# A change to a kernel

A Trainium2 kernel in Tile for eight cores. Each change is traced through the code before it is run; then its result is given, and at the end why.

## The inputs

From the reference program:

~~~python
D_MODEL = 1024
BATCH = 1
SEQ = 512
DEPTH = 2
DIFF_HEADS = 4
DIFF_HD = 64
DIFF_W = DIFF_HEADS * 2 * DIFF_HD
MLA_HEADS = 8
MLA_NOPE = 64
MLA_ROPE = 32
MLA_V = 64
MLA_QK = MLA_NOPE + MLA_ROPE
Q_LORA = 256
KV_LORA = 128
MLA_W = MLA_HEADS * MLA_V
ROPE_THETA = 10000.0
CONV_W = 512
CONV_K = 3
N_BRANCH = 3
PEER_HEADS = 8
N_KEYS = 128
N_EXPERTS = N_KEYS * N_KEYS
PEER_DQ = 256
PEER_DK = PEER_DQ // 2
K_SUB = 16
PEER_TOPK = 16
PEER_CHUNK = 128
PLE_DIM = 256
BLOCK_Q = 128
NORM_EPS = 1e-6
NEG_INF = -1e30
IN_SPLITS = (DIFF_W, DIFF_W, DIFF_W, Q_LORA, KV_LORA, MLA_ROPE, CONV_W, CONV_W, CONV_W, N_BRANCH * D_MODEL)
D_IN = 3 * DIFF_W + Q_LORA + KV_LORA + MLA_ROPE + 3 * CONV_W + N_BRANCH * D_MODEL
kernel_name = "hybrid_diffattn_mla_shortconv_peer"
~~~

The reference program's inputs, by name, type and shape, before any split over the cores:

~~~text
x: bfloat16 [1, 512, 1024]
p: bfloat16 [2, 1, 512, 256]
g_mix: bfloat16 [2, 1024]
w_in: bfloat16 [2, 1024, 6560]
g_diff_q: bfloat16 [2, 64]
g_diff_k: bfloat16 [2, 64]
lam_q1: bfloat16 [2, 64]
lam_k1: bfloat16 [2, 64]
lam_q2: bfloat16 [2, 64]
lam_k2: bfloat16 [2, 64]
g_diff_sub: bfloat16 [2, 128]
g_cq: bfloat16 [2, 256]
w_uq: bfloat16 [2, 256, 768]
g_ckv: bfloat16 [2, 128]
w_ukv: bfloat16 [2, 128, 1024]
g_mla_q: bfloat16 [2, 96]
g_mla_k: bfloat16 [2, 96]
conv_w: bfloat16 [2, 3, 512]
w_br_diff: bfloat16 [2, 512, 1024]
w_br_mla: bfloat16 [2, 512, 1024]
w_br_conv: bfloat16 [2, 512, 1024]
w_out: bfloat16 [2, 1024, 1024]
g_ffn: bfloat16 [2, 1024]
w_query: bfloat16 [2, 1024, 2048]
sub_keys: bfloat16 [2, 2, 8, 128, 128]
u_experts: bfloat16 [2, 16384, 1024]
v_experts: bfloat16 [2, 16384, 1024]
g_ple: bfloat16 [2, 1024]
w_ple_gate: bfloat16 [2, 1024, 1024]
w_ple_proj: bfloat16 [2, 256, 1024]
~~~

## The kernel

This version passes the check below. Parts that the changes do not touch are left out, as marked.

~~~python
import math
import numpy as np
import ml_dtypes
import concourse.bass as bass
from concourse import mybir
F32 = mybir.dt.float32
BF = mybir.dt.bfloat16
FH = mybir.dt.float16
I32 = mybir.dt.int32
AF = mybir.ActivationFunctionType
ALU = mybir.AluOpType
AX = mybir.AxisListType
GRP = [list(range(8))]
CORES = ("core_a", "core_b", "hbm")
NEG = -1e30
CB2 = ("mdiag", "krs", "oblk", "o96", "o128", "iobf")
LNEXP = "natural_log_exp_and_others"
def input_shard_spec():
    m = CORES
    return {
        "x": (None, None, m),
        "g_mix": (None, m), "g_ffn": (None, m), "g_ple": (None, m),
# ... lines 23 to 30 left out
def _bf(a):
    return np.ascontiguousarray(np.asarray(a, np.float32).astype(ml_dtypes.bfloat16))
# ... lines 33 to 90 left out
def kernel(tc, ins, outs):
    nc = tc.nc
    V, S, P, T = nc.vector, nc.scalar, nc.gpsimd, nc.tensor
    TB = _tables()
# ... lines 95 to 97 left out
    MM = T.matmul
    NB = [6, 5, 3]
    UB = 5
# ... lines 101 to 107 left out
    def ps(shape=(128, 512), dt=F32):
        return pp.tile(list(shape), dt, name="mm", tag="mm")
    def pst(shape=(128, 1024), dt=BF):
        return pt.tile(list(shape), dt, name="tr", tag="tr")
    def cload(key, shape, dt=BF, src=None):
        tl = cp.tile(shape, dt, name="c_" + key)
        dq.dma_start(out=tl[:], in_=src if src is not None else dr[key][:])
        return tl
    cb1 = cload("cb1", [128, 512])
    ident = cb1[:, 0:128]
    sm8 = cb1[0:8, 128:512].rearrange("p (a n) -> p a n", a=3)
    xin = wp.tile([128, 4, 128], BF, name="xin", tag="pin", bufs=1)
    dq.dma_start(out=xin[:], in_=ins["x"][0].rearrange("(a p) d -> p a d", p=128))
    gv = cp.tile([128, 3, 2], BF, name="gv")
    for i, k in enumerate(("g_mix", "g_ffn", "g_ple")):
        dq.dma_start(out=gv[:, i, :], in_=ins[k].rearrange("l p -> p l"), allow_slow_non_contiguous=True)
    gvf = cp.tile([128, 3, 2], F32, name="gvf")
    V.tensor_copy(gvf[:], gv[:])
    ones = cp.tile([128, 128], BF, name="ones")
    V.memset(ones[:], 1.0)
    eps = cp.tile([128, 1], F32, name="eps")
    V.memset(eps[:], 1e-6)
    eps96 = cp.tile([128, 1], F32, name="eps96")
    V.memset(eps96[:], 96e-6)
    tc.keep_in_program_order(S.preload_act_table_set(LNEXP))
    x32 = hp.tile([128, 512], F32, name="x32")
    def load_a(l):
        w = {}
        win = ins["w_in"][l].rearrange("(k p) c -> p k c", p=128)
        wa = wp.tile([128, 8, 256], BF, name="wa")
        wqkv = wp.tile([128, 8, 3, 128], BF, name="wqkv")
# ... lines 139 to 142 left out
        def rest():
            for j in range(3):
                dq.dma_start(out=wqkv[:, :, j, :], in_=win[:, :, bass.ds(hid * 128 + j * 512, 128)])
            for j in (2, 3):
                dq.dma_start(out=wa[:, :, j * 64:(j + 1) * 64], in_=win[:, :, bass.ds(pid * 64 + offs[j], 64)])
        w["rest"] = rest
        return w
    def load_b0(l, w):
        wu = wp.tile([128, 4, 128], BF, name="wu")
        wkn = wp.tile([128, 2, 128], BF, name="wkn")
        wvv = wp.tile([128, 2, 64], BF, name="wvv")
# ... lines 154 to 163 left out
    def load_b(l, w):
        win = ins["w_in"][l].rearrange("(k p) c -> p k c", p=128)
        wg = wp.tile([128, 8, 3, 128], BF, name="wg")
        for b in range(3):
            dq.dma_start(out=wg[:, :, b, :], in_=win[:, :, bass.ds(pid * 128 + 3488 + b * 1024, 128)])
        w["wg"] = wg
    def load_c(l, w):
        wbd = wp.tile([128, 4, 128], BF, name="wbd")
        dq.dma_start(out=wbd[:], in_=ins["w_br_diff"][l].rearrange("(h p) d -> p h d", p=128))
        wbm = wp.tile([128, 4, 128], BF, name="wbm")
        dq.dma_start(out=wbm[:], in_=ins["w_br_mla"][l].rearrange("(p j) d -> p j d", j=4))
        wbc = wp.tile([128, 4, 128], BF, name="wbc")
        dq.dma_start(out=wbc[:], in_=ins["w_br_conv"][l].rearrange("(p j) d -> p j d", j=4))
        w["wbd"], w["wbm"], w["wbc"] = wbd, wbm, wbc
        wo = wp.tile([128, 8, 128], BF, name="wo")
        dq.dma_start(out=wo[:], in_=ins["w_out"][l].rearrange("(k p) d -> p k d", p=128))
        w["wo"] = wo
        wqy = wp.tile([128, 8, 256], BF, name="wqy")
        dq.dma_start(out=wqy[:], in_=ins["w_query"][l].rearrange("(k p) d -> p k d", p=128))
        w["wqy"] = wqy
        sk = wp.tile([128, 2, 128], BF, name="sk")
        dq.dma_start(out=sk[:], in_=ins["sub_keys"][l, :, 0].rearrange("a n d -> n a d"))
        w["sk"] = sk
    def load_ple(l, w):
        wpr = wp.tile([128, 2, 128], BF, name="wpr")
        dq.dma_start(out=wpr[:], in_=ins["w_ple_proj"][l].rearrange("(k p) d -> p k d", p=128))
        pin = wp.tile([128, 4, 256], BF, name="pin", tag="pin", bufs=1)
        dq.dma_start(out=pin[:], in_=ins["p"][l, 0].rearrange("(a p) f -> p a f", p=128))
        wpg = wp.tile([128, 8, 128], BF, name="wpg", tag="wpg", bufs=1)
        dq.dma_start(out=wpg[:], in_=ins["w_ple_gate"][l].rearrange("(k p) d -> p k d", p=128))
        w["wpg"], w["wpr"], w["pin"] = wpg, wpr, pin
    LI = [0.8 - 0.6 * math.exp(-0.3 * l) for l in range(2)]
    def load_gains():
        g8 = cp.tile([128, 2, 8], BF, name="g8")
# ... lines 198 to 208 left out
        gf = cp.tile([128, 2, 8], F32, name="gf")
        nlam = cp.tile([128, 2], F32, name="nlam")
        lq = wp.tile([128, 4, 2, 64], BF, name="lq", tag="wpg", bufs=1)
        for i, k in enumerate(("lam_q1", "lam_k1", "lam_q2", "lam_k2")):
            dq.dma_start(out=lq[:, i], in_=ins[k][:].unsqueeze(0).to_broadcast([128, 2, 64]))
        def compute():
            gains_compute(gf, g8, lq, nlam)
        return gf, nlam, compute
    def gains_compute(gf, g8, lq, nlam):
# ... lines 218 to 221 left out
        lp = hp.tile([128, 2, 2, 64], F32, name="lp", tag="prj", bufs=1)
# ... lines 223 to 225 left out
        ls = cp.tile([128, 2, 2], F32, name="ls")
        V.tensor_reduce(ls[:], lp[:], axis=AX.X, op=ALU.add)
        le = cp.tile([128, 2, 2], F32, name="le")
# ... lines 229 to 232 left out
    def load_gc():
        gc = cp.tile([64, 2, 8], BF, name="gc")
        P.memset(gc[:], 1.0)
        for l in range(2):
            dq.dma_start(out=gc[:, l, 0:4], in_=ins["g_cq"][l].rearrange("(r p) -> p r", p=64), allow_slow_non_contiguous=True)
            dq.dma_start(out=gc[:, l, 4:6], in_=ins["g_ckv"][l].rearrange("(r p) -> p r", p=64), allow_slow_non_contiguous=True)
        gcs = cp.tile([64, 2, 8], F32, name="gcs")
        P.tensor_tensor(gcs[:], gc[:], sel8.unsqueeze(1).to_broadcast([64, 2, 8]), op=ALU.mult)
        gcc = cp.tile([64, 2], F32, name="gcc")
        V.tensor_reduce(gcc[:], gcs[:], axis=AX.X, op=ALU.add)
        return gcc
    def warm(n):
        pw_ = pt.tile([128, 512], F32, name="tr", tag="tr")
        for _ in range(n):
            MM(pw_[:], lhsT=ident, rhs=cb1[:], start=True, stop=True)
    def sumsend(ap, sq, np_, nm):
        p1 = ps()
        MM(p1[0:1, :], lhsT=ones[0:np_, 0:1], rhs=sq[:], start=True, stop=True)
        ss = ap.tile([1, 2, 512], BF, name="ss_" + nm, tag="ss", bufs=1)
        S.activation(ss[:, 0], p1[0:1, :], AF.Copy)
        V.tensor_tensor(ss[:, 1], p1[0:1, :], ss[:, 0], op=ALU.subtract)
        return ss
    def summed(lhs, s8, np_):
        p2 = ps()
        for h in range(2):
            MM(p2[0:np_, :], lhsT=lhs, rhs=s8[:, h, :], start=(h == 0), stop=(h == 1))
        return p2
    def gather_norm(ap, l, which, nm, tr=False, dst=None, mid=lambda: warm(9)):
        xg = ap.tile([128, 512], FH, name="xg_" + nm, tag="b5", bufs=NB[0])
        V.tensor_scalar(xg[:], x32[:], gvf[:, which, l:l + 1], None, op0=ALU.mult)
        sq = ap.tile([128, 512], BF, name="sq_" + nm, tag="b5", bufs=NB[0])
        S.activation(sq[:], x32[:], AF.Square)
        ss = sumsend(ap, sq, 128, nm)
        XG = dst if dst is not None else hp.tile([128, 8, 512], FH, name="H")
        s8 = ap.tile([8, 2, 512], BF, name="s8_" + nm, tag="s8", bufs=1)
        with tc.collective(replica_groups=GRP, shared_outs=[XG[:], s8[:]], sems=2) as cc:
            i0 = cc.remote_dma_broadcast_einops(XG[:], xg[:], remote_sem=cc.sems[0], repeat="R p t -> S p R t")
            i1 = cc.remote_dma_broadcast_einops(s8[:], ss[:], remote_sem=cc.sems[1], repeat="R p h t -> S (R p) h t")
            cc.wait_inc(cc.sems[0], i0, acquire=[XG[:]])
            cc.wait_inc(cc.sems[1], i1, acquire=[s8[:]])
        mid()
        rb = rstd(ap, summed(sm8[:, 0, :], s8, 128)[:], 128, nm)
        if tr:
            return XG, rb, rstd_t(ap, s8, sm8[:, 0, 0:1], nm)
        return XG, rb
    def rstd(ap, p, np_, nm, cols=512, out=None, e=1e-6):
        ln = ap.tile([128, cols], F32, name="rl_" + nm, tag="f5", bufs=NB[1])
        S.activation(ln[0:np_, :], p, AF.Ln, bias=(eps if e == 1e-6 else eps96)[0:np_, :])
        r = out if out is not None else ap.tile([128, cols], F32, name="rr_" + nm, tag="r5", bufs=NB[2])
        S.activation(r[0:np_, :], ln[0:np_, :], AF.Exp, scale=-0.5)
        return r
    def rstd_t(ap, s8, col, nm):
        pt4 = ps()
        for a in range(4):
            for h in range(2):
                MM(pt4[:, a:a + 1], lhsT=s8[:, h, a * 128:(a + 1) * 128], rhs=col, start=(h == 0), stop=(h == 1))
        rt = ap.tile([128, 4], F32, name="rt_" + nm)
        S.activation(rt[:], pt4[:, 0:4], AF.Ln, bias=eps[:])
        S.activation(rt[:], rt[:], AF.Exp, scale=-0.5)
        return rt
    ust, VEs = {}, {}
    def u_load(l, e):
        if e < 16:
            ust[l, e] = wp.tile([128, 1024], BF, name="ust", bufs=UB)
            dq.dma_start(out=ust[l, e][:], in_=ins["u_experts"][l, e * 128:(e + 1) * 128, :])
    def v_load(l, e):
        if e == 0:
            VEs[l] = cp.tile([128, 16, 1024], BF, name="VE")
        dq.dma_start(out=VEs[l][:, e, :], in_=ins["v_experts"][l, e * 128:(e + 1) * 128, :])
    utp = {}
    def ut_pe(l, e):
        utp[e] = pst((128, 8, 128))
        for k in range(8):
            T.transpose(utp[e][:, k, :], ust[l, e][:, k * 128:(k + 1) * 128], ident)
        u_load(l, e + UB)
        if e == 0:
            load_ple(l, ws[l])
    def ut_ev(l, e):
        if e % 2 == 0:
            V.tensor_copy(UT[:, :, e * 128:(e + 1) * 128], utp[e][:])
        else:
            S.activation(UT[:, :, e * 128:(e + 1) * 128], utp[e][:], AF.Copy)
    def ut_tiles(l, a, b):
        for e in range(a, b):
            ut_pe(l, e)
            ut_ev(l, e)
    w = load_a(0)
    ws = {0: w}
    p0 = pst()
    for a in range(4):
        T.transpose(p0[:, a * 128:(a + 1) * 128], xin[:, a, :], ident)
    V.tensor_copy(x32[:], p0[:, 0:512])
    csel = cload("csel", [128, 10], F32, src=dr["csel"][bass.ds(pid, 1)].rearrange("o p f -> (o p) f"))
# ... lines 326 to 338 left out
    TC = 4
    iob = cp.tile([128, 128, TC], BF, name="iob")
    P.tensor_copy(iob[:], iobf.unsqueeze(2).to_broadcast([128, 128, TC]))
    ekey = cp.tile([128, 200], I32, name="ekey")
    P.memset(ekey[:], 0)
    UT = cp.tile([128, 8, 2048], BF, name="UT")
    for e in range(UB):
        u_load(0, e)
    for l in range(2):
        gf, nlam = gfa[:, l, :], nlama[:, l:l + 1]
        with tc.sbuf_pool(name="pa%d" % l, bufs=1, reuse_waits="tile") as ap:
            NB[:] = [6, 8, 3]
            f5 = lambda nm, np_=128, cols=512: ap.tile([np_, cols], F32, name=nm, tag="f5", bufs=NB[1])
            b5 = lambda nm, np_=128, cols=512, dt=BF: ap.tile([np_, cols], dt, name=nm, tag="b5", bufs=NB[0])
            c5 = lambda nm, np_=128, cols=512, dt=FH: ap.tile([np_, cols], dt, name=nm, tag="c5", bufs=3)
            H, r, rT = gather_norm(ap, l, 0, "a", tr=True, mid=(lambda: warm(9)) if l == 0 else (lambda: ut_tiles(1, 4, 8)))
            wa, wqkv = w["wa"], w["wqkv"]
            msa = tc.manual_schedule(engines={mybir.EngineType.DVE, mybir.EngineType.Activation, mybir.EngineType.Pool}); msa.__enter__()
            def proj(lhs):
                p = ps()
                for k in range(8):
                    MM(p[:], lhsT=lhs(k), rhs=H[:, k, :], start=(k == 0), stop=(k == 7))
                return p
            X = {}
            def p_A(): X["A"] = proj(lambda k: wa[:, k, 0:128])
            def p_B(): X["B"] = proj(lambda k: wa[:, k, 128:256])
            def p_q(): X["q"] = proj(lambda k: wqkv[:, k, 0, :])
            def p_k(): X["k"] = proj(lambda k: wqkv[:, k, 1, :])
            def p_v():
                X["v"] = ps((128, 4, 128))
                for a in range(4):
                    for k in range(8):
                        MM(X["v"][:, a, :], lhsT=H[:, k, a * 128:(a + 1) * 128], rhs=wqkv[:, k, 2, :], start=(k == 0), stop=(k == 7))
# ... lines 372 to 375 left out
            CT = ap.tile([128, 8, 512], FH, name="CT", tag="XG", bufs=1)
            cs8 = ap.tile([8, 2, 512], BF, name="cs8", tag="s8", bufs=1)
            def c_chain():
                V.tensor_tensor(cu[:], X["A"][0:64, :], r[0:64, :], op=ALU.mult)
                S.activation(csq[:], cu[:], AF.Square)
                V.tensor_scalar(cT[0:64, :], cu[:], g1, None, op0=ALU.mult)
                V.scalar_tensor_tensor(cT[64:128, :], cu[:], g1, cT[0:64, :], op0=ALU.mult, op1=ALU.subtract)
            def c_send():
                css = sumsend(ap, csq, 64, "c")
                with tc.collective(replica_groups=GRP, shared_outs=[CT[:], cs8[:]], sems=2) as cc:
                    i0 = cc.remote_dma_broadcast_einops(CT[:], cT[:], remote_sem=cc.sems[0], repeat="R p t -> S p R t")
                    i1 = cc.remote_dma_broadcast_einops(cs8[:], css[:], remote_sem=cc.sems[1], repeat="R p h t -> S (R p) h t")
                    cc.wait_inc(cc.sems[0], i0, acquire=[CT[:]])
                    cc.wait_inc(cc.sems[1], i1, acquire=[cs8[:]])
            cx = ap.tile([128, 512], F32, name="cx")
            kn = ap.tile([128, 512], FH, name="kn")
            vd = ap.tile([128, 4, 128], FH, name="vd")
            def d_cx():
                V.tensor_tensor(cx[64:128, :], X["A"][64:128, :], r[64:128, :], op=ALU.mult)
                P.tensor_tensor(cx[64:128, :], cx[64:128, :], r[64:128, :], op=ALU.mult)
            def d_q():
                qr = f5("qr")
                V.tensor_tensor(qr[:], X["q"][:], r[:], op=ALU.mult)
                pqv = qr[:].rearrange("p (b s t) -> p b s t", b=2, s=2)
                t1 = ap.tile([128, 2, 128], F32, name="t1", tag="f5", bufs=NB[1])
                V.tensor_scalar(t1[:], pqv[:, :, 0, :], sel[:, 0:1], None, op0=ALU.mult)
                qs = ap.tile([128, 2, 128], F32, name="qs", tag="f5", bufs=NB[1])
                V.scalar_tensor_tensor(qs[:], pqv[:, :, 1, :], sel[:, 1:2], t1[:], op0=ALU.mult, op1=ALU.add)
                X["qs"] = qs[:].rearrange("p b t -> p (b t)")
                qsq = b5("qsq", cols=256)
                S.activation(qsq[:], X["qs"], AF.Square)
                X["qsq"] = qsq
            def p_n():
                qsq = X["qsq"]
                X["pn"] = ps()
                MM(X["pn"][:, 0:256], lhsT=oblk, rhs=qsq[:], start=True, stop=True)
            def d_k():
                X["kr"] = f5("kr_")
                V.tensor_tensor(X["kr"][:], X["k"][:], r[:], op=ALU.mult)
                ksq = b5("ksq")
                S.activation(ksq[:], X["kr"][:], AF.Square)
                X["ksq"] = ksq
            def p_n2():
                ksq = X["ksq"]
                X["pn2"] = ps()
                MM(X["pn2"][:], lhsT=oblk, rhs=ksq[:], start=True, stop=True)
            def d_qn():
                rq = rstd(ap, X["pn"][:, 0:256], 128, "q", 256)
                X["qn"] = c5("qn", cols=256)
                V.scalar_tensor_tensor(X["qn"][:], X["qs"], gf[:, 0:1], rq[:], op0=ALU.mult, op1=ALU.mult)
            def d_kn():
                rk = rstd(ap, X["pn2"][:], 128, "k")
                V.scalar_tensor_tensor(kn[:], X["kr"][:], gf[:, 1:2], rk[:], op0=ALU.mult, op1=ALU.mult)
            def d_v():
                V.tensor_tensor(vd[:], X["v"][:], rT[:].unsqueeze(2).to_broadcast([128, 4, 128]), op=ALU.mult)
            u = ap.tile([128, 514], F32, name="u")
            yc = ap.tile([128, 512], FH, name="yc")
            YC = ap.tile([128, 4, 512], FH, name="YC")
            cw = gf[:, 5:8]
            def conv_u():
                P.memset(u[64:128, 0:2], 0.0)
                V.tensor_tensor(u[64:128, 2:514], X["B"][64:128, :], cx[64:128, :], op=ALU.mult)
                X["cbs"] = f5("cbs")
                V.tensor_tensor(X["cbs"][64:128, :], X["B"][0:64, :], r[0:64, :], op=ALU.mult)
            def conv_y():
                X["ys"] = ys = [f5("y%d" % i) for i in range(3)]
                for i in range(3):
                    S.activation(ys[i][64:128, :], u[64:128, i:i + 512], AF.Copy, scale=cw[64:128, i:i + 1])
            def conv_p():
                ys = X["ys"]
                P.tensor_tensor(ys[0][64:128, :], ys[0][64:128, :], ys[1][64:128, :], op=ALU.add)
                P.tensor_tensor(ys[0][64:128, :], ys[0][64:128, :], ys[2][64:128, :], op=ALU.add)
                P.tensor_tensor(yc[64:128, :], ys[0][64:128, :], X["cbs"][64:128, :], op=ALU.mult)
                with tc.collective(replica_groups=GRP, shared_outs=[YC[:]], sems=1) as cc:
                    i1 = cc.remote_dma_broadcast_einops(YC[:], yc[64:128, :], remote_sem=cc.sems[0], repeat="R (i j) t -> S (R i) j t", sizes={"j": 4})
                    cc.wait_inc(cc.sems[0], i1, acquire=[YC[:]])
            RK = ap.tile([128, 512], F32, name="RK")
            kh = ap.tile([96, 2, 512], FH, name="kh")
            qh = ap.tile([96, 2, 512], FH, name="qh")
            vm = ap.tile([128, 4, 64], FH, name="vm")
            fq = ap.tile([128, 4], F32, name="fq")
            def m_rk():
                P.memset(RK[64:128, :], 1.0)
                rstd(ap, summed(sm8[:, 2, 0:64], cs8, 64)[0:64, :], 64, "ckv", out=RK)
            def p_mk():
                X["mk"] = ps()
                MM(X["mk"][:], lhsT=krs, rhs=CT[:, 6, :], start=True, stop=False)
                for c in range(2):
                    MM(X["mk"][:], lhsT=w["wkn"][:, c, :], rhs=CT[:, 4 + c, :], start=False, stop=(c == 1))
            def p_mq():
                X["mq"] = ps()
                for c in range(4):
                    MM(X["mq"][:], lhsT=w["wu"][:, c, :], rhs=CT[:, c, :], start=(c == 0), stop=(c == 3))
            def p_mv():
                X["mv"] = ps((128, 4, 64))
                for a in range(4):
                    for c in range(2):
                        MM(X["mv"][:, a, :], lhsT=CT[:, 4 + c, a * 128:(a + 1) * 128], rhs=w["wvv"][:, c, :], start=(c == 0), stop=(c == 1))
            def m_zk():
                X["zk"] = f5("zk")
                V.tensor_tensor(X["zk"][:], X["mk"][:], RK[:], op=ALU.mult)
                zzk = b5("zzk")
                S.activation(zzk[:], X["zk"][:], AF.Square)
                X["zzk"] = zzk
            def p_z():
                zzk = X["zzk"]
                X["pz"] = ps()
                MM(X["pz"][0:96, :], lhsT=o96[:, 0:96], rhs=zzk[:], start=True, stop=True)
            def m_kg():
                X["kg"] = kg = f5("kg")
                V.scalar_tensor_tensor(kg[:], X["zk"][:], gf[:, 3:4], cs, op0=ALU.mult, op1=ALU.mult)
                V.tensor_tensor(kg[64:96, :], kg[64:96, :], kg[96:128, :], op=ALU.add)
            def m_qsq():
                zzq = b5("zzq")
                S.activation(zzq[:], X["mq"][:], AF.Square)
                X["zzq"] = zzq
            def p_zq():
                zzq = X["zzq"]
                X["pzq"] = ps()
                for a in range(4):
                    MM(X["pzq"][:, a:a + 1], lhsT=zzq[:, a * 128:(a + 1) * 128], rhs=o96[:, 0:1], start=True, stop=True)
            def m_qg():
                X["qg"] = qg = f5("qg")
                V.scalar_tensor_tensor(qg[:], X["mq"][:], gf[:, 2:3], cs, op0=ALU.mult, op1=ALU.mult)
                V.tensor_tensor(qg[64:96, :], qg[64:96, :], qg[96:128, :], op=ALU.add)
            def m_rt():
                X["rc"] = rstd_t(ap, cs8, sm8[:, 1, 0:1], "cq")
                X["rv"] = rstd_t(ap, cs8, sm8[:, 2, 0:1], "cv")
            def m_k():
                rrk = rstd(ap, X["pz"][0:96, :], 96, "mk", e=96e-6)
                kq = f5("kq", 96)
                V.tensor_tensor(kq[:], X["kg"][0:96, :], rrk[0:96, :], op=ALU.mult)
                S.activation(kh[:, 0, :], kq[:], AF.Copy)
                V.tensor_tensor(kh[:, 1, :], kq[:], kh[:, 0, :], op=ALU.subtract)
            def m_q():
                S.activation(qh[:, 0, :], X["qg"][0:96, :], AF.Copy)
                P.tensor_tensor(qh[:, 1, :], X["qg"][0:96, :], qh[:, 0, :], op=ALU.subtract)
            def m_fq():
                V.tensor_tensor(fq[:], X["pzq"][:, 0:4], X["rc"][:], op=ALU.mult)
                V.tensor_tensor(fq[:], fq[:], X["rc"][:], op=ALU.mult)
                S.activation(fq[:], fq[:], AF.Ln, bias=eps96[:])
                S.activation(fq[:], fq[:], AF.Exp, scale=-0.5)
                V.tensor_tensor(fq[:], fq[:], X["rc"][:], op=ALU.mult)
            def m_v():
                V.tensor_tensor(vm[:], X["mv"][:], X["rv"][:].unsqueeze(2).to_broadcast([128, 4, 64]), op=ALU.mult)
            sc = 0.125
            nm = ap.tile([128, 4], F32, name="nm")
            zs = ap.tile([128, 4], F32, name="zs")
            nms = ap.tile([128, 4], F32, name="nms")
            rz = ap.tile([128, 4], F32, name="rz")
            el = ap.tile([128, 2, 256], FH, name="el")
            eh = ap.tile([128, 2, 512], FH, name="eh")
            dg = ap.tile([128, 4, 128], FH, name="dg")
            at = ap.tile([128, 6, 128], FH, name="at")
            def d_s(m):
                r0, r1 = 64 * m, 64 * m + 64
                p, ph = ps(), ps()
                MM(p[:, 0:256], lhsT=ident, rhs=bias[:, 0:256], start=True, stop=False)
                MM(p[:, 0:256], lhsT=X["qn"][r0:r1, 0:128], rhs=kn[r0:r1, 0:256], start=False, stop=True)
                MM(ph[:], lhsT=ident, rhs=bias[:, 256:768], start=True, stop=False)
                MM(ph[:], lhsT=X["qn"][r0:r1, 128:256], rhs=kn[r0:r1, :], start=False, stop=True)
                X["d", m] = (p, ph)
            def d_e(m):
                p, ph = X["d", m]
                V.tensor_reduce(nm[:, m:m + 1], p[:, 0:256], axis=AX.X, op=ALU.max, negate=True)
                V.tensor_scalar(nms[:, m:m + 1], nm[:, m:m + 1], sc, None, op0=ALU.mult)
                V.tensor_reduce(nm[:, 2 + m:3 + m], ph[:], axis=AX.X, op=ALU.max, negate=True)
                V.tensor_scalar(nms[:, 2 + m:3 + m], nm[:, 2 + m:3 + m], sc, None, op0=ALU.mult)
                S.activation(el[:, m, :], p[:, 0:256], AF.Exp, bias=nms[:, m:m + 1], scale=sc, accum_out=zs[:, m:m + 1])
                S.activation(eh[:, m, :], ph[:], AF.Exp, bias=nms[:, 2 + m:3 + m], scale=sc, accum_out=zs[:, 2 + m:3 + m])
            def d_dg():
                V.reciprocal(rz[:], zs[:])
                V.tensor_scalar(rz[:, 1:2], rz[:, 1:2], nlam, None, op0=ALU.mult)
                V.tensor_scalar(rz[:, 3:4], rz[:, 3:4], nlam, None, op0=ALU.mult)
                for i in range(4):
                    V.tensor_scalar(dg[:, i, :], ident, rz[:, i:i + 1], None, op0=ALU.mult)
            def d_p():
                X["pa"], X["pb"] = ps((128, 4, 128)), ps((128, 4, 128))
                for kb in range(2):
                    for m in range(2):
                        MM(X["pa"][:, kb, :], lhsT=el[:, m, kb * 128:(kb + 1) * 128], rhs=dg[:, m, :], start=(m == 0), stop=(m == 1))
                for kb in range(4):
                    for m in range(2):
                        MM(X["pb"][:, kb, :], lhsT=eh[:, m, kb * 128:(kb + 1) * 128], rhs=dg[:, 2 + m, :], start=(m == 0), stop=(m == 1))
            def d_at():
                V.tensor_copy(at[:, 0:2, :], X["pa"][:, 0:2, :])
                S.activation(at[:, 2:6, :], X["pb"][:], AF.Copy)
            YD = ap.tile([128, 2, 8, 128], FH, name="YD")
            def d_o():
                po = X["po"] = ps()
                for kb in range(2):
                    MM(po[:, 0:128], lhsT=vd[:, kb, :], rhs=at[:, kb, :], start=(kb == 0), stop=(kb == 1))
                for kb in range(4):
                    MM(po[:, 128:256], lhsT=vd[:, kb, :], rhs=at[:, 2 + kb, :], start=(kb == 0), stop=(kb == 3))
                X["osq"] = b5("osq", cols=256)
                S.activation(X["osq"][:], po[:, 0:256], AF.Square)
            def d_on():
                X["pon"] = ps()
                MM(X["pon"][:, 0:256], lhsT=o128, rhs=X["osq"][:], start=True, stop=True)
            def d_y():
                ro = rstd(ap, X["pon"][:, 0:256], 128, "o", 256)
                yd = c5("yd", cols=256)
                V.scalar_tensor_tensor(yd[:], X["po"][:, 0:256], gf[:, 4:5], ro[:], op0=ALU.mult, op1=ALU.mult)
                with tc.collective(replica_groups=GRP, shared_outs=[YD[:]], sems=1) as cc:
                    i0 = cc.remote_dma_broadcast_einops(YD[:], yd[:].rearrange("p (b t) -> p b t", b=2), remote_sem=cc.sems[0], repeat="R p b t -> S p b R t")
                    cc.wait_inc(cc.sems[0], i0, acquire=[YD[:]])
            mnm = ap.tile([128, 4], F32, name="mnm")
            mzs = ap.tile([128, 4], F32, name="mzs")
            mn2 = ap.tile([128, 4], F32, name="mn2")
            em = ap.tile([128, 4, 512], FH, name="em", tag="E4", bufs=1)
            mrz = ap.tile([128, 4], F32, name="mrz")
            mdg = ap.tile([128, 4, 128], FH, name="mdg")
            mt = ap.tile([128, 10, 128], FH, name="mt")
            def m_s(b):
                pm = X["m", b] = ps()
                n = 128 * (b + 1)
                for x, y in ((0, 0), (1, 0), (0, 1)):
                    MM(pm[:, 0:n], lhsT=qh[:, x, b * 128:(b + 1) * 128], rhs=kh[:, y, 0:n], start=(x + y == 0), stop=False)
                MM(pm[:, n - 128:n], lhsT=ident, rhs=mdiag, start=False, stop=True)
            def m_e(b):
                pm, n = X["m", b], 128 * (b + 1)
                V.tensor_reduce(mnm[:, b:b + 1], pm[:, 0:n], axis=AX.X, op=ALU.max, negate=True)
                V.tensor_tensor(mn2[:, b:b + 1], mnm[:, b:b + 1], fq[:, b:b + 1], op=ALU.mult)
                S.activation(em[:, b, 0:n], pm[:, 0:n], AF.Exp, bias=mn2[:, b:b + 1], scale=fq[:, b:b + 1], accum_out=mzs[:, b:b + 1])
            def m_z(b):
                V.reciprocal(mrz[:, b:b + 1], mzs[:, b:b + 1])
                V.tensor_scalar(mdg[:, b, :], ident, mrz[:, b:b + 1], None, op0=ALU.mult)
            def m_t():
                pT = X["pT"] = [ps((128, 4, 128)) for _ in range(3)]
                for b in (3, 2, 1, 0):
                    for kb in range(b + 1):
                        ti, off = {0: (0, b), 1: (1, b - 1), 2: (2, b - 2), 3: (2, 2)}[kb]
                        MM(pT[ti][:, off, :], lhsT=em[:, b, kb * 128:(kb + 1) * 128], rhs=mdg[:, b, :], start=True, stop=True)
            def m_mt():
                pT = X["pT"]
                S.activation(mt[:, 7:10, :], pT[2][:, 0:3, :], AF.Copy)
                V.tensor_copy(mt[:, 4:7, :], pT[1][:, 0:3, :])
                S.activation(mt[:, 0:4, :], pT[0][:], AF.Copy)
            YM = X["YM"] = ap.tile([128, 4, 512], FH, name="YM", tag="E4", bufs=1)
            def m_o():
                pmo = ps()
                for n_, (kb, o, nb) in enumerate(((0, 0, 4), (1, 4, 3), (2, 7, 2), (3, 9, 1))):
                    MM(pmo[0:64, kb * 128:512], lhsT=vm[:, kb, :], rhs=mt[:, o:o + nb, :], start=(n_ == 0), stop=(n_ == 3))
                ym = c5("ym", 64)
                V.tensor_copy(ym[:], pmo[0:64, :])
                with tc.collective(replica_groups=GRP, shared_outs=[YM[:]], sems=1) as cc:
                    i2 = cc.remote_dma_broadcast_einops(YM[:], ym[:], remote_sem=cc.sems[0], repeat="R (i j) t -> S (R i) j t", sizes={"j": 4})
                    cc.wait_inc(cc.sems[0], i2, acquire=[YM[:]])
            gs = ap.tile([128, 3, 512], FH, name="gs")
            def g_p(b): X["g", b] = proj(lambda k: w["wg"][:, k, b, :])
            def g_v(b):
                ge = X["ge", b] = f5("ge%d" % b)
                V.tensor_tensor(ge[:], X["g", b][:], r[:], op=ALU.mult)
                V.tensor_scalar(ge[:], ge[:], -80.0, None, op0=ALU.max)
            def g_s(b):
                ge = X["ge", b]
                S.activation(ge[:], ge[:], AF.Exp, scale=-1.0)
                S.activation(ge[:], ge[:], AF.Ln, bias=1.0)
                S.activation(gs[:, b, :], ge[:], AF.Exp, scale=-1.0)
            def br_m():
                p = ps()
                for j in range(4):
                    MM(p[:], lhsT=w["wbm"][:, j, :], rhs=YM[:, j, :], start=(j == 0), stop=(j == 3))
                X["m1"] = f5("m1")
                V.tensor_tensor(X["m1"][:], gs[:, 1, :], p[:], op=ALU.mult)
            def br_d():
                YDv = YD[:].rearrange("p b (h s) t -> p h b s t", s=2)
                p = ps()
                for h in range(4):
                    MM(p[:], lhsT=w["wbd"][:, h, :], rhs=YDv[:, h], start=(h == 0), stop=(h == 3))
                X["m0"] = f5("m0")
                V.tensor_tensor(X["m0"][:], gs[:, 0, :], p[:], op=ALU.mult)
            def br_c():
                p = ps()
                for j in range(4):
                    MM(p[:], lhsT=w["wbc"][:, j, :], rhs=YC[:, j, :], start=(j == 0), stop=(j == 3))
                X["m2"] = f5("m2")
                V.tensor_tensor(X["m2"][:], gs[:, 2, :], p[:], op=ALU.mult)
            def br_cm():
                P.tensor_tensor(X["m2"][:], X["m2"][:], X["m1"][:], op=ALU.add)
            MX = ap.tile([128, 8, 512], FH, name="MX", tag="XG", bufs=1)
            def br_send():
                mx = b5("mx", dt=FH)
                V.tensor_tensor(mx[:], X["m0"][:], X["m2"][:], op=ALU.add)
                with tc.collective(replica_groups=GRP, shared_outs=[MX[:]], sems=1) as cc:
                    i0 = cc.remote_dma_broadcast_einops(MX[:], mx[:], remote_sem=cc.sems[0], repeat="R p t -> S p R t")
                    cc.wait_inc(cc.sems[0], i0, acquire=[MX[:]])
            def up(*es):
                for e in es:
                    ut_pe(l, e)
            def ue(*es):
                for e in es:
                    ut_ev(l, e)
            n0 = 8 * l
            p_A(); p_q(); c_chain(); c_send(); d_cx(); p_k(); d_q(); p_v(); d_k()
            if l == 0:
                gains()
            p_n(); d_qn(); p_mk(); m_rk(); p_mq(); p_n2(); d_v(); m_zk(); p_B(); m_kg(); d_kn(); m_qsq()
            p_z(); m_qg(); g_p(1); d_s(0); m_k(); m_q(); m_rt(); p_zq(); m_fq(); conv_u(); conv_y(); conv_p()
            m_s(3); m_s(2); g_v(1); m_e(3); m_e(2); m_s(1); m_s(0); d_s(1); d_e(0); m_e(1); m_e(0); p_mv(); g_p(0)
            m_v(); m_z(3); m_z(2); m_z(1); m_z(0); m_t(); m_mt(); d_e(1); m_o(); d_dg(); g_p(2); g_v(0)
            d_p(); d_at(); g_s(1); up(n0); d_o(); g_s(0); d_on(); ue(n0); d_y(); g_v(2); g_s(2)
            up(n0 + 1); ue(n0 + 1); br_m(); up(n0 + 2); br_c(); br_cm(); ue(n0 + 2); up(n0 + 3); ue(n0 + 3); br_d(); br_send()
            for e in range(n0 + 4, n0 + 8):
                up(e); ue(e)
            pw = ps()
            for k in range(8):
                MM(pw[:], lhsT=w["wo"][:, k, :], rhs=MX[:, k, :], start=(k == 0), stop=(k == 7))
            V.tensor_tensor(x32[:], x32[:], pw[:], op=ALU.add)
            for e in range(n0 + 8, 16):
                up(e); ue(e)
            msa.__exit__(None, None, None)
        skT = wp.tile([128, 2, 128], BF, name="skT")
        prj = hp.tile([128, 512], BF, name="prj", tag="prj", bufs=1)
        def fill_b():
            ptr = pst((128, 8, 128))
            for a in range(2):
                T.transpose(ptr[:, a, :], w["sk"][:, a, :], ident)
            V.tensor_copy(skT[:], ptr[:, 0:2, :])
            ptr = pst((128, 8, 128))
            for a in range(4):
                for f in range(2):
                    T.transpose(ptr[:, f * 4 + a, :], w["pin"][:, a, f * 128:(f + 1) * 128], ident)
            pTt = ap.tile([128, 2, 512], BF, name="pTt", tag="q2", bufs=1)
            S.activation(pTt[:].rearrange("p f t -> p (f t)"), ptr[:].rearrange("p a t -> p (a t)"), AF.Copy)
            ppj = ps()
            for f in range(2):
                MM(ppj[:], lhsT=w["wpr"][:, f, :], rhs=pTt[:, f, :], start=(f == 0), stop=(f == 1))
            S.activation(prj[:], ppj[:], AF.Copy)
            warm(5)
        with tc.sbuf_pool(name="pb%d" % l, bufs=1, reuse_waits="tile") as ap:
            NB[:] = [2, 1, 1]
            XB, r = gather_norm(ap, l, 1, "b", mid=fill_b, dst=ap.tile([128, 8, 512], FH, name="XB", tag="snd", bufs=2))
            H = hp.tile([128, 8, 512], FH, name="H")
            qT = ap.tile([128, 2, 512], FH, name="qT", tag="q2", bufs=1)
            r16 = ap.tile([128, 512], FH, name="r16")
            S.activation(r16[:], r[:], AF.Copy)
            for k in range(8):
                (P if k in (4, 7) else V).tensor_tensor(H[:, k, :], XB[:, k, :], r16[:], op=ALU.mult)
            AT = ap.tile([128, 2, 16, 8, 32], FH, name="AT")
            def u_tile(e):
                pu = ps()
                for k in range(8):
                    MM(pu[:], lhsT=UT[:, k, e * 128:(e + 1) * 128], rhs=H[:, k, :], start=(k == 0), stop=(k == 7))
                S.activation(AT[:, :, e].rearrange("p h r t -> p r h t"), pu[:].rearrange("p (r h t) -> p r h t", r=8, h=2), AF.Gelu)
# ... lines 721 to 725 left out
            se = ap.tile([128, 4, 2, 128], I32, name="se", tag="e4", bufs=1)
            for t2 in range(2):
                pss = ps((128, 4, 128))
                for q in range(4):
                    tt, a = t2 * 2 + q // 2, q % 2
                    MM(pss[:, q, :], lhsT=qT[:, a, tt * 128:(tt + 1) * 128], rhs=skT[:, a, :], start=True, stop=True)
                V.scalar_tensor_tensor(se[:, 2 * t2:2 * t2 + 2].rearrange("p a b n -> p (a b) n"), pss[:].bitcast(I32), -128,
                                       iota7[:].unsqueeze(1).to_broadcast([128, 4, 128]), op0=ALU.bitwise_and, op1=ALU.bitwise_or)
            for e in range(8):
                u_tile(e)
            hold = ap.tile([1, 2], FH, name="hold")
            dq.dma_start(out=hold[:], in_=qT[0:1, 1, 0:2])
            hold = ap.tile([1, 2], BF, name="hold2")
            for e in range(8):
                v_load(l, e)
            sef = se[:].bitcast(F32)
            TT = ap.tile([128, 2, 2, 4, 16], F32, name="TT")
            for tt in range(4):
                for a in range(2):
                    o = TT[:, a, 0, tt, :]
                    V.max(o[:, 0:8], sef[:, tt, a, :])
                    s2 = ap.tile([128, 128], F32, name="s2", bufs=2)
                    V.match_replace(s2[:], o[:, 0:8], sef[:, tt, a, :], -3e38)
                    V.max(o[:, 8:16], s2[:])
            ids = ap.tile([128, 2, 64], I32, name="ids")
            for a in range(2):
# ... lines 752 to 754 left out
            cand = ap.tile([128, 2, 4, 50], F32, name="cand")
# ... lines 756 to 767 left out
            bst = ap.tile([128, 4, 16], F32, name="bst")
            for tt in range(4):
                V.max(bst[:, tt, 0:8], cand[:, 0, tt, :])
                s3 = ap.tile([128, 50], F32, name="s3", bufs=2)
                V.match_replace(s3[:], bst[:, tt, 0:8], cand[:, 0, tt, :], -3e38)
                V.max(bst[:, tt, 8:16], s3[:])
            msk = ap.tile([128, 4, 50], F32, name="msk")
            V.tensor_tensor(msk[:], cand[:, 0], bst[:, :, 15:16].to_broadcast([128, 4, 50]), op=ALU.is_ge)
            dlt = ap.tile([128, 4, 50], F32, name="dlt")
# ... lines 777 to 779 left out
            idi = ap.tile([128, 200], I32, name="idi")
            V.tensor_scalar(idi[:], cand[:, 1].rearrange("p t n -> p (t n)"), 65536.0, None, op0=ALU.mult)
            V.tensor_tensor(idi[:], idi[:], ekey[:], op=ALU.bitwise_or)
            key = ap.tile([128, 4, 50], F32, name="key")
            V.tensor_tensor(key[:].rearrange("p t n -> p (t n)"), idi[:].bitcast(F32), msk[:].rearrange("p t n -> p (t n)"), op=ALU.mult)
            kv = ap.tile([128, 4, 16], F32, name="kv")
            for tt in range(4):
                V.max(kv[:, tt, 0:8], key[:, tt, :])
                s3 = ap.tile([128, 50], F32, name="s3", bufs=2)
                V.match_replace(s3[:], kv[:, tt, 0:8], key[:, tt, :], 0.0)
                V.max(kv[:, tt, 8:16], s3[:])
            kvf = kv[:].rearrange("p t k -> p (t k)")
            ix = ap.tile([128, 2, 64], I32, name="ix")
            V.tensor_scalar(ix[:, 0, :], kvf.bitcast(I32), 23, None, op0=ALU.logical_shift_right)
            V.tensor_scalar(ix[:, 1, :], kvf.bitcast(I32), 16, 127, op0=ALU.logical_shift_right, op1=ALU.bitwise_and)
            sp = ap.tile([128, 4, 3, 16], BF, name="sp")
# ... lines 796 to 798 left out
            zg = ap.tile([128, 4], F32, name="zg")
            V.tensor_reduce(zg[:], gvw, axis=AX.X, op=ALU.add)
            rg = ap.tile([128, 4], F32, name="rg")
# ... lines 802 to 804 left out
            for tt in range(4):
                T.transpose(ptr[0:48, tt * 128:(tt + 1) * 128], sp[:, tt].rearrange("p c k -> p (c k)"), ident)
            sps = ap.tile([48, 8, 64], BF, name="sps")
            V.tensor_copy(sps[:].rearrange("p s t -> p (s t)"), ptr[0:48, 0:512])
            spr = ap.tile([128, 3, 64], BF, name="spr")
            with tc.collective(replica_groups=GRP, shared_outs=[spr[:]], sems=1) as cc:
                i0 = cc.remote_dma_broadcast_einops(spr[:], sps[:], remote_sem=cc.sems[0], rearrange="R (c k) S t -> S (R k) c t", sizes={"c": 3})
                cc.wait_inc(cc.sems[0], i0, acquire=[spr[:]])
            for e in range(8, 10):
                u_tile(e)
            un = [10]
            dq.dma_start(out=hold[:], in_=spr[0:1, 0, 0:2])
            for e in range(8, 16):
                v_load(l, e)
            Gr = ap.tile([128, 2, 8, 16, 32], FH, name="Gr")
            for hf in range(2):
                Gs = ap.tile([128, 8, 16, 32], FH, name="Gs", tag="snd", bufs=2)
                Gv = Gs[:].rearrange("p s i t -> p t (s i)")
                for c2 in range(32 // TC):
                    t0 = hf * 32 + c2 * TC
                    o2 = ap.tile([128, 128, TC], BF, name="o2", bufs=2)
                    o1 = ap.tile([128, 128, TC], BF, name="o1", bufs=2)
                    bc = lambda j: spr[:, j, t0:t0 + TC].unsqueeze(1).to_broadcast([128, 128, TC])
                    V.tensor_tensor(o2[:], iob[:], bc(1), op=ALU.is_equal)
                    V.tensor_tensor(o1[:], iob[:], bc(0), op=ALU.is_equal)
                    V.tensor_tensor(o1[:], o1[:], bc(2), op=ALU.mult)
                    for g4 in range(TC // 4):
                        pg = ps((128, 4, 128))
                        for t in range(4):
                            MM(pg[:, t, :], lhsT=o2[:, :, g4 * 4 + t], rhs=o1[:, :, g4 * 4 + t], start=True, stop=True)
                        tq = c2 * TC + g4 * 4
                        S.activation(Gv[:, tq:tq + 4, :], pg[:], AF.Copy)
                    if c2 % 2 == 1 and un[0] < 16:
                        u_tile(un[0])
# ... lines 839 to 852 left out
            def v_half(hf, lo, hi, Os):
                for dt in range(lo, hi):
                    pvv = ps()
                    for e in range(16):
                        MM(pvv[:, 0:256], lhsT=VEs[l][:, e, dt * 128:(dt + 1) * 128], rhs=AT[:, hf, e].rearrange("p r t -> p (r t)"), start=(e == 0), stop=(e == 15))
                    if dt % 2 == 0:
                        V.tensor_copy(Os[:, dt, :], pvv[:, 0:256])
                    else:
                        S.activation(Os[:, dt, :], pvv[:, 0:256], AF.Copy)
            def v_send(hf, Os):
                Or = ap.tile([128, 8, 256], FH, name="Or", tag="e4", bufs=1)
                with tc.collective(replica_groups=GRP, shared_outs=[Or[:]], sems=1) as cc:
                    i0 = cc.remote_dma_broadcast_einops(Or[:], Os[:], remote_sem=cc.sems[0], rearrange="R p S f -> S p R f")
                    cc.wait_inc(cc.sems[0], i0, acquire=[Or[:]])
                return Or
            def v_add(hf, Or):
                prs = ps()
                for r_ in range(8):
                    MM(prs[:, 0:256], lhsT=ident, rhs=Or[:, r_, :], start=(r_ == 0), stop=(r_ == 7))
                xv = x32[:].rearrange("p (r h t) -> p h r t", r=8, h=2)[:, hf]
                V.tensor_tensor(xv, xv, prs[:, 0:256].rearrange("p (r t) -> p r t", r=8), op=ALU.add)
# ... lines 874 to 876 left out
            Os0 = ap.tile([128, 8, 256], FH, name="Os", tag="snd", bufs=2)
            v_half(0, 0, 8, Os0)
            Or0 = v_send(0, Os0)
            Os1 = ap.tile([128, 8, 256], FH, name="Os", tag="snd", bufs=2)
# ... lines 881 to 884 left out
        with tc.sbuf_pool(name="pc%d" % l, bufs=1, reuse_waits="tile") as ap:
# ... lines 886 to 890 left out
            ge = ap.tile([128, 512], F32, name="gep", tag="f5", bufs=NB[1])
# ... lines 892 to 900 left out
            else:
                xo = ap.tile([128, 512], BF, name="xo")
# ... lines 903 to 906 left out
                xt = ap.tile([128, 4, 128], BF, name="xt")
                V.tensor_copy(xt[:].rearrange("p a d -> p (a d)"), ptr[:, 0:512])
                XO = ap.tile([128, 4, 1024], BF, name="XO")
# ... lines 910 to 919 left out
~~~

## The check

Each version is built for the chip and then run in the instruction-level simulator with its race detector on. The run must end, and the outputs must be finite and agree with the reference within bounds. A version can fail by a data race, a semaphore race, a deadlock, NaN or inf, wrong values, a read of memory that it has not written, or a refusal by the build. The simulator fills memory that was never written with NaN and refuses most reads of bytes that still belong to an earlier tile. Tile gives a tile its slot at its first write; tiles of one tag take their slots in the order in which the code first writes them, while other ready work may be reordered; a deadlock over slots is found when the kernel is built. The race detector takes semaphore waits and drains, with what follows from them, as order. Queue order serves between TensorE's matmuls and transposes, except in the row-tile case below; on another engine it does not order a compute instruction's write after an earlier compute instruction's read, whatever the distance. It also counts as data races, when nothing orders them, two engines on one PSUM bank and 32-partition quadrant, reads included; two matmuls from different row tiles of one tiling mode into one bank and quadrant; and two Pool instructions in which different Q7 cores both read or both write the same 16 partitions, the cores being counted from each operand's start partition. A wait on an engine's compute instruction covers its earlier compute instructions. Most reads of SBUF or PSUM bytes last written under another tensor's name are refused, padding included.

## Change 1, to the kernel above

~~~diff
--- before.py
+++ after.py
@@ -307,8 +307,8 @@
         u_load(l, e + UB)
         if e == 0:
             load_ple(l, ws[l])
-    def ut_ev(l, e):
-        if e % 2 == 0:
+    def ut_ev(l, e, act=False):
+        if e % 2 == 0 and not act:
             V.tensor_copy(UT[:, :, e * 128:(e + 1) * 128], utp[e][:])
         else:
             S.activation(UT[:, :, e * 128:(e + 1) * 128], utp[e][:], AF.Copy)
@@ -351,7 +351,7 @@
             f5 = lambda nm, np_=128, cols=512: ap.tile([np_, cols], F32, name=nm, tag="f5", bufs=NB[1])
             b5 = lambda nm, np_=128, cols=512, dt=BF: ap.tile([np_, cols], dt, name=nm, tag="b5", bufs=NB[0])
             c5 = lambda nm, np_=128, cols=512, dt=FH: ap.tile([np_, cols], dt, name=nm, tag="c5", bufs=3)
-            H, r, rT = gather_norm(ap, l, 0, "a", tr=True, mid=(lambda: warm(9)) if l == 0 else (lambda: ut_tiles(1, 4, 8)))
+            H, r, rT = gather_norm(ap, l, 0, "a", tr=True, mid=(lambda: warm(9)) if l == 0 else (lambda: ut_tiles(1, 4, 9)))
             wa, wqkv = w["wa"], w["wqkv"]
             msa = tc.manual_schedule(engines={mybir.EngineType.DVE, mybir.EngineType.Activation, mybir.EngineType.Pool}); msa.__enter__()
             def proj(lhs):
@@ -548,7 +548,10 @@
                 V.tensor_scalar(rz[:, 1:2], rz[:, 1:2], nlam, None, op0=ALU.mult)
                 V.tensor_scalar(rz[:, 3:4], rz[:, 3:4], nlam, None, op0=ALU.mult)
                 for i in range(4):
-                    V.tensor_scalar(dg[:, i, :], ident, rz[:, i:i + 1], None, op0=ALU.mult)
+                    if i % 2:
+                        S.activation(dg[:, i, :], ident, AF.Copy, scale=rz[:, i:i + 1])
+                    else:
+                        V.tensor_scalar(dg[:, i, :], ident, rz[:, i:i + 1], None, op0=ALU.mult)
             def d_p():
                 X["pa"], X["pb"] = ps((128, 4, 128)), ps((128, 4, 128))
                 for kb in range(2):
@@ -558,8 +561,8 @@
                     for m in range(2):
                         MM(X["pb"][:, kb, :], lhsT=eh[:, m, kb * 128:(kb + 1) * 128], rhs=dg[:, 2 + m, :], start=(m == 0), stop=(m == 1))
             def d_at():
-                V.tensor_copy(at[:, 0:2, :], X["pa"][:, 0:2, :])
-                S.activation(at[:, 2:6, :], X["pb"][:], AF.Copy)
+                S.activation(at[:, 0:2, :], X["pa"][:, 0:2, :], AF.Copy)
+                V.tensor_copy(at[:, 2:6, :], X["pb"][:])
             YD = ap.tile([128, 2, 8, 128], FH, name="YD")
             def d_o():
                 po = X["po"] = ps()
@@ -599,7 +602,10 @@
                 S.activation(em[:, b, 0:n], pm[:, 0:n], AF.Exp, bias=mn2[:, b:b + 1], scale=fq[:, b:b + 1], accum_out=mzs[:, b:b + 1])
             def m_z(b):
                 V.reciprocal(mrz[:, b:b + 1], mzs[:, b:b + 1])
-                V.tensor_scalar(mdg[:, b, :], ident, mrz[:, b:b + 1], None, op0=ALU.mult)
+                if b % 2:
+                    S.activation(mdg[:, b, :], ident, AF.Copy, scale=mrz[:, b:b + 1])
+                else:
+                    V.tensor_scalar(mdg[:, b, :], ident, mrz[:, b:b + 1], None, op0=ALU.mult)
             def m_t():
                 pT = X["pT"] = [ps((128, 4, 128)) for _ in range(3)]
                 for b in (3, 2, 1, 0):
@@ -617,7 +623,7 @@
                 for n_, (kb, o, nb) in enumerate(((0, 0, 4), (1, 4, 3), (2, 7, 2), (3, 9, 1))):
                     MM(pmo[0:64, kb * 128:512], lhsT=vm[:, kb, :], rhs=mt[:, o:o + nb, :], start=(n_ == 0), stop=(n_ == 3))
                 ym = c5("ym", 64)
-                V.tensor_copy(ym[:], pmo[0:64, :])
+                S.activation(ym[:], pmo[0:64, :], AF.Copy)
                 with tc.collective(replica_groups=GRP, shared_outs=[YM[:]], sems=1) as cc:
                     i2 = cc.remote_dma_broadcast_einops(YM[:], ym[:], remote_sem=cc.sems[0], repeat="R (i j) t -> S (R i) j t", sizes={"j": 4})
                     cc.wait_inc(cc.sems[0], i2, acquire=[YM[:]])
@@ -626,7 +632,7 @@
             def g_v(b):
                 ge = X["ge", b] = f5("ge%d" % b)
                 V.tensor_tensor(ge[:], X["g", b][:], r[:], op=ALU.mult)
-                V.tensor_scalar(ge[:], ge[:], -80.0, None, op0=ALU.max)
+                (V if b == 2 else P).tensor_scalar(ge[:], ge[:], -80.0, None, op0=ALU.max)
             def g_s(b):
                 ge = X["ge", b]
                 S.activation(ge[:], ge[:], AF.Exp, scale=-1.0)
@@ -666,24 +672,22 @@
             def ue(*es):
                 for e in es:
                     ut_ev(l, e)
-            n0 = 8 * l
+            n0 = 9 * l
             p_A(); p_q(); c_chain(); c_send(); d_cx(); p_k(); d_q(); p_v(); d_k()
             if l == 0:
                 gains()
             p_n(); d_qn(); p_mk(); m_rk(); p_mq(); p_n2(); d_v(); m_zk(); p_B(); m_kg(); d_kn(); m_qsq()
             p_z(); m_qg(); g_p(1); d_s(0); m_k(); m_q(); m_rt(); p_zq(); m_fq(); conv_u(); conv_y(); conv_p()
             m_s(3); m_s(2); g_v(1); m_e(3); m_e(2); m_s(1); m_s(0); d_s(1); d_e(0); m_e(1); m_e(0); p_mv(); g_p(0)
-            m_v(); m_z(3); m_z(2); m_z(1); m_z(0); m_t(); m_mt(); d_e(1); m_o(); d_dg(); g_p(2); g_v(0)
-            d_p(); d_at(); g_s(1); up(n0); d_o(); g_s(0); d_on(); ue(n0); d_y(); g_v(2); g_s(2)
-            up(n0 + 1); ue(n0 + 1); br_m(); up(n0 + 2); br_c(); br_cm(); ue(n0 + 2); up(n0 + 3); ue(n0 + 3); br_d(); br_send()
-            for e in range(n0 + 4, n0 + 8):
+            m_z(3); m_z(2); m_z(1); m_z(0); m_v(); m_t(); m_mt(); m_o(); d_e(1); g_v(0); d_dg(); g_p(2)
+            d_p(); d_at(); g_s(1); up(n0); d_o(); g_s(0); d_on(); ue(n0); d_y(); g_v(2); up(n0 + 1); g_s(2)
+            ue(n0 + 1); br_m(); br_c(); br_cm(); br_d(); br_send()
+            for e in range(n0 + 2, n0 + 7):
                 up(e); ue(e)
             pw = ps()
             for k in range(8):
                 MM(pw[:], lhsT=w["wo"][:, k, :], rhs=MX[:, k, :], start=(k == 0), stop=(k == 7))
             V.tensor_tensor(x32[:], x32[:], pw[:], op=ALU.add)
-            for e in range(n0 + 8, 16):
-                up(e); ue(e)
             msa.__exit__(None, None, None)
         skT = wp.tile([128, 2, 128], BF, name="skT")
         prj = hp.tile([128, 512], BF, name="prj", tag="prj", bufs=1)
@@ -702,7 +706,10 @@
             for f in range(2):
                 MM(ppj[:], lhsT=w["wpr"][:, f, :], rhs=pTt[:, f, :], start=(f == 0), stop=(f == 1))
             S.activation(prj[:], ppj[:], AF.Copy)
-            warm(5)
+            if l == 0:
+                ut_tiles(0, 7, 10)
+            else:
+                warm(5)
         with tc.sbuf_pool(name="pb%d" % l, bufs=1, reuse_waits="tile") as ap:
             NB[:] = [2, 1, 1]
             XB, r = gather_norm(ap, l, 1, "b", mid=fill_b, dst=ap.tile([128, 8, 512], FH, name="XB", tag="snd", bufs=2))
@@ -733,6 +740,9 @@
                                        iota7[:].unsqueeze(1).to_broadcast([128, 4, 128]), op0=ALU.bitwise_and, op1=ALU.bitwise_or)
             for e in range(8):
                 u_tile(e)
+                if l == 0 and e % 2 == 1:
+                    ut_pe(0, 10 + e // 2)
+                    ut_ev(0, 10 + e // 2, True)
             hold = ap.tile([1, 2], FH, name="hold")
             dq.dma_start(out=hold[:], in_=qT[0:1, 1, 0:2])
             hold = ap.tile([1, 2], BF, name="hold2")
@@ -812,6 +822,9 @@
                 cc.wait_inc(cc.sems[0], i0, acquire=[spr[:]])
             for e in range(8, 10):
                 u_tile(e)
+                if l == 0:
+                    ut_pe(0, 6 + e)
+                    ut_ev(0, 6 + e, True)
             un = [10]
             dq.dma_start(out=hold[:], in_=spr[0:1, 0, 0:2])
             for e in range(8, 16):
~~~

### Trace

1. Hunks in order.
 - `ut_ev` gains `act`, which sends the UT evacuation to ACT.
 - Layer-1 `mid` becomes `ut_tiles(1, 4, 9)`: UT columns, `ust` slots, tag `tr`.
 - `d_dg`: odd `dg` blocks go to ACT, scaled by `rz`.
 - `d_at`: the two PSUM copies swap engines.
 - `m_z`: odd `mdg` blocks go to ACT.
 - `m_o`: `ym` is evacuated by ACT.
 - `g_v`: the clamp goes to Pool for b = 0 and 1 (tag `f5`).
 - The schedule: `n0 = 9*l`; `m_v`, `d_e(1)`, `g_v(0)`, `g_p(2)` and the UT tiles move; the trailing `range(n0 + 8, 16)` loop goes.
 - `fill_b`: layer 0 does `ut_tiles(0, 7, 10)` instead of `warm(5)`.
 - `u_tile` loops: layer 0 builds tiles 10–13, then 14–15.

2. Is every UT block written once, before its reader? Layer 0: `up(0)`, `up(1)`, `range(2, 7)` give 0–6, and `fill_b` gives 7, 8, 9. The first loop with e = 1, 3, 5, 7 gives 10, 11, 12, 13, and the second with e = 8, 9 gives `6 + e` = 14, 15. `u_tile(0..7)` reads columns 0–1023, all done by then; `u_tile(8)` and `u_tile(9)` read tiles from `fill_b`; `u_tile(10)` is first called in the `Gr` loop, after tile 15. Layer 1: `mid` gives 4–8, then 9, 10 and `range(11, 16)`, so 4–15 are covered. Tiles 0–3 of layer 1 must come from left-out lines, as before, since the old `mid` also began at 4. No hole.

3. Do the `ust` loads keep up? Five slots start with e = 0–4, and each `ut_pe(l, e)` issues `u_load(l, e + 5)`. `ut_pe(0, 7)` loads 12 into the slot of 7, `ut_pe(0, 10)` loads 15, and `ut_pe(0, 11)` onward loads nothing because of `if e < 16`. Each transpose finds its key; each DMA waits only for transposes already issued. In layer 1, `ut_pe(1, 3)` loads 8, which the longer `mid` consumes. `load_ple` still fires at e = 0, so `w["pin"]` exists for `fill_b`.

4. Could the layer-1 `u_load` calls now come before tiles 10–15 of layer 0 are done? Those calls are in left-out lines. If they lay at 721–725, layer-1 loads would take slots ahead of `u_load(0, 15)`. The lines from the `se` tile on show `qT` already filled, so 721–725 must hold its production, and the later gaps at 839 and beyond follow `ut_pe(0, 15)`. Nothing printed puts the calls early; this remains an unseen dependence.

5. Does the `hold` DMA on `dq` close a cycle? The queue carries `u_load(0, 15)`, then `hold` reading `qT`, then `v_load`s. The load waits for transposes of tile 10, which follow `u_tile(1)` and need only already loaded data. `u_tile` needs H and UT, neither of which waits on `hold`. No cycle. The second `hold` DMA follows tiles 14 and 15, which need no further load.

6. PSUM tag `tr`: can two `utp` tiles be outstanding? The order is `up(n0); d_o(); g_s(0); d_on(); ue(n0); d_y(); g_v(2); up(n0 + 1); g_s(2)`, then `ue(n0 + 1)`. In the written order one is live at a time, and each evacuation precedes the next allocation; `ue(n0 + 1)` in layer 0 is odd, so ACT evacuates after `g_s(2)`, which needs `ge2` only. In `fill_b` both `ptr` tiles are evacuated before tile 7. In the u loops `ut_ev` follows `ut_pe` directly.

7. PSUM tag `mm` under the fixed engine order. Allocation: `p1, ph1` (from `d_s(1)`), `mv`, `g0`, three `pT`, `pmo`, `g2`, `pa`, `pb`. `m_v` still comes before `m_t`, so the three `pT` tiles need six live in all, with `p1`, `ph1`, `g0`: the old count. Now `m_o` precedes `d_e(1)`: does `pmo` have to wait for `p1`? `m_mt` frees three banks first, and a slot comes from whatever is free, so at most four are live with `pmo`. `d_e(1)` and `g_v(0)` then free three before `g2`, which in the old order was allocated before `g_v(0)`. Pressure does not rise.

8. ACT and DVE order across `d_dg`. DVE: `reciprocal` needs `zs` from `d_e(1)` on ACT, earlier in ACT order. ACT then waits for `rz[:, 1:2]` and `rz[:, 3:4]` after the `nlam` products, as those writes precede the loop. `S.activation(..., AF.Copy, scale=...)` with a per-partition F32 scale is the form `conv_y` has; the Trainium skill's ScalarE page allows a `[128,1]` pointer scale. The output is `ident` times scale in FH, the same value. `m_z(3)` and `m_z(1)` read separate `mrz` columns from those DVE writes next. `m_t` and `d_p` depend on both writers.

9. `d_at`: ACT reads `pa[:, 0:2]`, the only written blocks; DVE reads all four of `pb`. The tiles are separate, and each PSUM tile is padded to a bank, so no collision. Shapes are 2×128 and 4×128. `ym` on ACT reads `pmo[0:64, :]`; the first matmul covers all 512 columns. ACT writes FH to SBUF, so the PSUM write-width rule is not involved.

10. Pool clamp: `ge` is SBUF F32, so Pool may touch it. Pool accessed `ys` at start partition 64: could that and the clamp put different Q7 cores on the same partitions? The skill's GPSIMD page says consecutive Pool instructions are no barrier between cores. Here `V.tensor_tensor(ge[:], ...)` lies between: it takes the slot after the release of the earlier tile, and Pool waits on it. That chain orders the clamp, by semaphores, only after the accesses to the tile that last held its slot. The clamp reads and writes 128 partitions from 0 in place, so within it each core meets its own lanes, but `ys` was accessed from 64, so between the two different cores meet partitions 64–127, and the pair needs an order. ACT's `Exp` in `g_s` depends on it.

11. Could Pool stall on a collective and block ACT? The clamp for b = 1 follows `conv_p`, that for b = 0 follows `m_o`. Even if waits for YC and YM sit on Pool, every core sends before waiting, and neither send needs `gs` or `ge`. `d_cx` already has a Pool operation after `c_send`. `br_m` waits for YM on DVE, after all of its core's earlier sends.

12. Tag order: `f5` runs `ge1, ge0, rl_o, ge2, m1, m2, m0` before and after. `c5` has `csq, cT, qn, ym, yd` in three buffers. YM reuses `em` in `E4` after `m_t` has read it. No new tile is created, so space is unchanged. Values stay as before: the clamp and copies are the same arithmetic.

13. The forecast is a pass. The riskiest new access is the late UT writes (10–15) beside `u_tile` reads; `un = [10]` after the loop that writes 14 and 15 closes it. The remaining doubt is the unseen position of the layer-1 `u_load` calls.

Verdict before the run: it passes the check (chance of passing: 85 in 100).

### Result

The version passed the check.

## Why change 1 passed

A near version deadlocked:

~~~text
concourse.bass_interp.DeadlockException: Deadlock detected!
Tile ust_704 (needed by I-705, InstDMACopy from kernel.py::297) is waiting for a slot of tag 'ust' (without tag= or offset=, a tile's tag is its name) of pool 'wp' (bufs=5); all of that tag's slots are held by ust_219, ust_221, ust_223, ust_225, ust_227.
Tile mm_623 (needed by I-626, InstMatmult from kernel.py::614) is waiting for a slot of tag 'mm' (without tag= or offset=, a tile's tag is its name) of pool 'pp' (bufs=6); all of that tag's slots are held by mm_474, mm_576, mm_577, mm_603, mm_621, mm_622.
[cut]
~~~

From that version to this one:

~~~diff
--- before.py
+++ after.py
@@ -679,6 +679,6 @@
             p_n(); d_qn(); p_mk(); m_rk(); p_mq(); p_n2(); d_v(); m_zk(); p_B(); m_kg(); d_kn(); m_qsq()
             p_z(); m_qg(); g_p(1); d_s(0); m_k(); m_q(); m_rt(); p_zq(); m_fq(); conv_u(); conv_y(); conv_p()
-            m_s(3); m_s(2); m_e(3); m_e(2); m_s(1); m_s(0); d_s(1); d_e(0); m_e(1); m_e(0); p_mv(); g_p(0)
-            m_z(3); m_z(2); m_z(1); m_z(0); m_v(); m_t(); m_mt(); d_e(1); m_o(); d_dg(); g_v(1); g_p(2); g_v(0)
+            m_s(3); m_s(2); g_v(1); m_e(3); m_e(2); m_s(1); m_s(0); d_s(1); d_e(0); m_e(1); m_e(0); p_mv(); g_p(0)
+            m_z(3); m_z(2); m_z(1); m_z(0); m_v(); m_t(); m_mt(); m_o(); d_e(1); g_v(0); d_dg(); g_p(2)
             d_p(); d_at(); g_s(1); up(n0); d_o(); g_s(0); d_on(); ue(n0); d_y(); g_v(2); up(n0 + 1); g_s(2)
             ue(n0 + 1); br_m(); br_c(); br_cm(); br_d(); br_send()
~~~

The tightest place is PSUM tag `mm`, whose six slots the message prints. At `m_t()`, `p, ph` of `d_s(1)` and the tile of `g_p(0)` are live, and `[ps((128, 4, 128)) for _ in range(3)]` needs three more: exactly six. They fit because `g_v(1)` stands before `m_e(3)`, so DVE reads the `g_p(1)` tile and releases it early, and because `m_v()` precedes `m_t()`, releasing the `p_mv` tile.

The near version ran `g_v(1)` after `d_dg()`. Counted in the order in which the code creates tiles and instructions, its holders were `mm_474` (`g_p(1)`), `mm_576` and `mm_577` (`d_s(1)`), `mm_603` (`g_p(0)`), and `mm_621`, `mm_622`, the first two `pT` tiles; `mm_623` is the third. `m_mt()` needed that third tile, yet `d_e(1)` and `g_v(1)`, which would free slots, stood after `m_mt()` under `tc.manual_schedule`. The `ust_704` wait is likely a consequence, since later transposes release those slots.

The rule comes from the message and the settled slot order: a tile takes a slot at its first write, and a slot is freed only after its tile's last access. In the passing order `m_mt()` frees three slots for `pmo`; `d_e(1)` and `g_v(0)` then free three more. The `m_s(3)` line is unchanged by the change; the line after it is rewritten.

On a chip. No chip run of this version is shown, and a pass in the simulator leaves that open.

The trace in hindsight. Step 7 decided it: three `pT` tiles beside `p1, ph1`, `g0` make six. It leaned on the old count, because the capacity of six is not printed in the code, and it did not name the early `g_v(1)` that keeps `g1` out of the count. Step 13 ranked the UT writes as riskiest; the near version shows the `mm` slots were tighter.

False, step 11: "`br_m` waits for YM on DVE". `rhs=YM[:, j, :]` is read by the TensorE matmul; DVE waits for `p`.

Step 4 rested on left-out lines for the layer-1 `u_load` calls; the pass shows their placement causes no failure here. Step 2 rested on left-out lines for layer-1 tiles 0–3.

To carry over. When a manually ordered schedule moves the reader of a PSUM tile, count the slots of its tag at the next group allocation, and check that no slot that group needs is released only by work ordered after the group's own evacuation.
